# A change to a kernel

A Trainium2 kernel in Tile. Each change is traced through the code before it is run; then its result is given, and at the end why.

## The inputs

From the reference program:

~~~python
D_MODEL = 1024
BATCH = 1
SEQ = 512
DEPTH = 2
PLE_DIM = 256
GRID_W = 64
EPS = 1e-6
ROPE_THETA = 10000.0
HA = 4
DH_A = 64
DV_A = 2 * DH_A
WIDTH_A = HA * DV_A
QBLK = 128
CB = 512
CONV_W = 31
HC = 8
DC = 64
WIDTH_C = HC * DC
NA_KR = 8
NA_KC = 16
D_FF = int(math.ceil(8 * D_MODEL / 3 / 256) * 256)
COLS = [
    HA * 2 * DH_A,
    HA * 2 * DH_A,
    WIDTH_A,
    2 * CB,
    WIDTH_C,
    WIDTH_C,
    WIDTH_C,
    3 * D_MODEL,
]
SPLITS = list(np.cumsum(COLS)[:-1].tolist())
D_IN = int(sum(COLS))
kernel_name = "hybrid_diffattn_conformer_natten_block"
_drawn_inputs = setup_inputs
def setup_inputs(seed: int = 0) -> dict:
    key = jax.random.key(seed)
    ks = iter(jax.random.split(key, 32))
    L, D = DEPTH, D_MODEL
    def nrm(shape, scale):
        return jax.random.normal(next(ks), shape, jnp.float32) * scale
    def gain(shape):
        return 1.0 + nrm(shape, 0.02)
    return {
        "x": nrm((BATCH, SEQ, D), 1.0),
        "p": nrm((DEPTH, BATCH, SEQ, PLE_DIM), 1.0),
        "norm_mix": gain((L, D)),
        "w_in": nrm((L, D, D_IN), D ** -0.5),
        "lam_q1": nrm((L, DH_A), 0.1),
        "lam_k1": nrm((L, DH_A), 0.1),
        "lam_q2": nrm((L, DH_A), 0.1),
        "lam_k2": nrm((L, DH_A), 0.1),
        "subln_g": gain((L, DV_A)),
        "conv_w": nrm((L, CONV_W, 1, CB), CONV_W ** -0.5),
        "conv_b": nrm((L, CB), 0.02),
        "cln_g": gain((L, CB)),
        "cln_b": nrm((L, CB), 0.02),
        "rpb": nrm((L, HC, 2 * NA_KR - 1, 2 * NA_KC - 1), 0.02),
        "w_br_a": nrm((L, WIDTH_A, D), WIDTH_A ** -0.5),
        "w_br_b": nrm((L, CB, D), CB ** -0.5),
        "w_br_c": nrm((L, WIDTH_C, D), WIDTH_C ** -0.5),
        "w_o": nrm((L, D, D), D ** -0.5),
        "norm_ffn": gain((L, D)),
        "w_ffn_gate": nrm((L, D, D_FF), D ** -0.5),
        "w_ffn_up": nrm((L, D, D_FF), D ** -0.5),
        "w_ffn_down": nrm((L, D_FF, D), D_FF ** -0.5),
        "norm_ple": gain((L, D)),
        "w_ple_in": nrm((L, PLE_DIM, D), PLE_DIM ** -0.5),
        "w_ple_gate": nrm((L, D, D), D ** -0.5),
        "norm_final": gain((D,)),
    }
def setup_inputs(seed=0):
    import zlib
    import numpy as np
    out = dict(_drawn_inputs(seed))
    spreads = {}
    factors = {'norm_mix': 2.743,
     'subln_g': 5.781,
     'conv_b': 3.297,
     'cln_g': 5.805,
     'cln_b': 6.187,
     'rpb': 8.0,
     'norm_ffn': 3.454,
     'norm_ple': 8.0,
     'norm_final': 2.804}
    for name, (base, spread) in spreads.items():
        noise = np.random.default_rng([zlib.crc32(name.encode()), seed]).standard_normal(out[name].shape)
        drawn = base * np.exp(spread * noise) if base else spread * noise
        out[name] = __import__('jax').numpy.asarray(drawn.astype(out[name].dtype))
    for name, factor in factors.items():
        out[name] = (out[name] * factor).astype(out[name].dtype)
    return out
~~~

## The kernel

This version passes the check below. Parts that the changes do not touch are left out, as marked.

~~~python
import math
import numpy as np
import concourse.bass as bass
import concourse.bacc as bacc
import concourse.tile as tile
from concourse import mybir
from concourse.bass_utils import run_bass_kernel_spmd
from concourse.masks import make_identity
F32 = mybir.dt.float32
F32R = mybir.dt.float32r
I32 = mybir.dt.int32
AF = mybir.ActivationFunctionType
ALU = mybir.AluOpType
AX = mybir.AxisListType
PSUM = bass.MemoryType.PSUM
DRAM = bass.MemoryType.DRAM
P = 128
L = 2
S = 512
GW = 64
GR = 8
D = 1024
KD = 8
HA = 4
HC = 8
CB = 512
CON3W = 31
HALO = CON3W // 2
NA_KR = 8
NA_KC = 16
NW = 448
KEYS = ((0, 192), (64, 256), (192, 256), (320, 192))
PLE = 256
DFF = 2816
NFB = DFF // P
PARTS = (range(0, 8), range(8, 15), range(15, 22))
EPS = 1e-6
OFF_QA, OFF_KA, OFF_VA, OFF_GLU = 0, 512, 1024, 1536
OFF_QC, OFF_KC, OFF_VC, OFF_G = 2560, 3072, 3584, 4096
FILL = -1.0e30
PAR_L = 8 + 8 + 8 + 1 + 4 + 4 + 4 + 4 * CON3W
PAR = L * PAR_L + 8
WARM = 8
BG = dict(glu=2, natten=1, values=3, diff=1, gatec=2, branchc=2, gateb=4, mergea=4, mergea2=2)
FIRST = (["v"] * 4 + ["pt"] * 2 + ["y", "b"], ["y"] * 5 + ["pt"] * 2 + ["b"])
EARLY = 6
QUARTERS = (2, 4, 6)
ORDER = (0, 2, 4, 6, 1, 3, 5, 7)
GAP = 144
HIGH = 200
WAIT = 3
SOON = 20
VALW = 2
BACC = dict(dynamic_dma_scratch_size=1024)
def lam_init(i):
    return 0.8 - 0.6 * math.exp(-0.3 * i)
class Net:
# ... lines 58 to 64 left out
        self.live = []
# ... lines 66 to 71 left out
    def run(self, gen):
        e = [self.now, gen, self.phase]
        self.live.append(e)
        self.step(e)
        return e
    def step(self, e):
        ph, self.phase = self.phase, e[2]
        try:
            e[0] = self.now + next(e[1])
            e[2] = self.phase
        except StopIteration:
            self.live.remove(e)
        self.phase = ph
    def tick(self):
        self.now += 1
        for e in list(self.live):
            while e in self.live and e[0] <= self.now:
                self.step(e)
        if self.queue and max(self.free, self.queue[0][0]) <= self.now:
            _, gen, ph, gap = self.queue.pop(0)
            self.free = self.now + gap
            old, self.phase = self.phase, ph
            self.run(gen)
            self.phase = old
    def later(self, gen, delay, gap):
        self.queue.append((self.now + delay, gen, self.phase, gap))
    def drain(self, e):
        while e in self.live:
            self.step(e)
    def chunk(self):
        self.chunks += 1
        if self.chunks % 4 == 0:
            self.tick()
    def ready(self, fn):
        if self.rb is not None:
            fn()
        else:
            self.wait.append((self.phase, fn))
    def nm(self, s):
        self.uid += 1
        return f"{self.phase}_{s}_{self.uid}"
    def sb(self, tag, shape, dt=F32, bufs=None):
        return self.pool.tile(shape, dt, name=self.nm(tag), tag=tag, bufs=bufs or self.bufs[tag])
    def parts_of(self, tag, shape, n, dt=F32):
        t = self.sb(tag, [P, n, *shape], dt)
        return [t[:, k] for k in range(n)]
    def ps(self, tag, shape=(P, 512), dt=F32):
        return self.psum.tile(list(shape), dt, name=self.nm(tag), tag=tag, bufs=self.pbufs[tag])
    def act(self, out, in_, func, table=None, **kw):
        i = self.nc.scalar.activation(out, in_, func, **kw)
        if table is not None:
            if table != self.act_set:
                self.act_prev, self.act_now, self.act_set = self.act_now, [], table
            for q in self.act_prev:
                self.tc.add_manual_dep(
                    i.ins, q,
                    mybir.DependencyInfo(mybir.DependencyClass.NoSync, mybir.DependencyReason.DATA),
                    reason="table",
                )
            self.act_now.append(i.ins.name)
        return i
    def tt(self, out, a, b, op):
        return self.nc.vector.tensor_tensor(out, a, b, op)
    def stt(self, out, a, s, b, op0, op1):
        return self.nc.vector.scalar_tensor_tensor(out, a, s, b, op0, op1)
    def split(self, hi, lo, src):
        self.act(hi, src, AF.Copy)
        return self.tt(lo, src, hi.bitcast(F32), ALU.subtract)
    def weights(self, ap, n):
        with self.tc.high_priority(offset=min(self.w_ahead, self.tc.cur_priority - self.p0)):
            raw = self.sb("wr", [P, 1024])
            hi = self.sb("wh", [P, 1024], F32R)
            lo = self.sb("wl", [P, 1024], F32R)
            self.nc.sync.dma_start(raw[:, :n], ap[:, :n])
            self.low = self.split(hi[:, :n], lo[:, :n], raw[:, :n])
        return hi, lo
    def mm3(self, out, wh, wl, ah, al, first, last):
        mm = self.nc.tensor.matmul
        mm(out, wh, ah, start=first, stop=False)
        mm(out, wh, al, start=False, stop=False)
        mm(out, wl, ah, start=False, stop=last)
    def gemm(self, out, ap, acts, first=True, last=True):
        n = len(acts)
        for o in range(0, n, 8):
            c = min(8, n - o)
            wh, wl = self.weights(ap[:, o * P:(o + c) * P], c * P)
            for k in range(c):
                s = slice(k * P, (k + 1) * P)
                h = self.halves(acts[o + k])
                self.mm3(out, wh[:, s], wl[:, s], h[0], h[1],
                         first and o + k == 0, last and o + k == n - 1)
                self.chunk()
    def pair(self, outs, aps, acts):
        n = len(acts)
        ws = [self.weights(ap, n * P) for ap in aps]
        for ks in (range(n - 1), (n - 1,)):
            for out, (wh, wl) in zip(outs, ws):
                for k in ks:
                    s = slice(k * P, (k + 1) * P)
                    self.mm3(out, wh[:, s], wl[:, s], *self.halves(acts[k]), k == 0, k == n - 1)
                    self.chunk()
    def norm(self, sq, n, waits, done, spread=True, eps=None):
        nc = self.nc
        yield waits[0]
        st = self.ps("tr", (P, 4, P))
        for c in range(4):
            nc.tensor.transpose(st[:, c, :], sq[:, c * P:(c + 1) * P], self.ident)
        with self.tc.high_priority(offset=min(200, self.tc.cur_priority - self.p0) if n == D and self.p0 is not None else 0):
            sm = self.sb("sm", [P, 4])
            nc.vector.tensor_reduce(out=sm, in_=st, op=ALU.add, axis=AX.X)
            ms = self.sb("sm", [P, 4])
            if eps is None:
                nc.vector.tensor_scalar(ms, sm, 1.0 / n, EPS, ALU.mult, ALU.add)
            else:
                self.stt(ms, sm, 1.0 / n, eps, ALU.mult, ALU.add)
            col = self.sb("rc", [P, 4])
            nc.gpsimd.tensor_tensor(col, ms, self.power, ALU.pow)
        yield waits[1]
        bc = self.ps("tr", (P, 4, P))
        for c in range(4):
            nc.tensor.transpose(bc[:, c, :], col[:, c:c + 1].to_broadcast([P, P]), self.ident)
        bc = bc.rearrange("p a b -> p (a b)")
        done(col, self.spread(bc) if spread else bc)
    def rows(self, col, rb):
        self.col, self.rb = col, rb
        wait, self.wait = self.wait, []
        for ph, fn in wait:
            old, self.phase = self.phase, ph
            fn()
            self.phase = old
        if self.xin:
            self.renorm = self.run(self.scaled(self.xin))
            self.xin = None
    def scaled(self, xs):
        for k, x in enumerate(xs):
            yield 1
            self.tt(x, x, self.rb, ALU.mult)
            self.hs.append(self.operand(x, self.par(self.i, "mix", k), "h"))
    def main_norm(self, sq, waits=(2, 2), x=None):
        self.col = self.rb = None
        self.xin, self.hs = x, []
        self.run(self.norm(sq, D, waits, self.rows))
    def spread(self, bc):
        r = self.sb("rb", [P, 512])
        self.act(r, bc, AF.Copy)
        return r
    def operand(self, x, g, h):
        if h == "b":
            h = self.sb(h, [P, 512], F32R), self.sb(h, [P, 512], F32R)
        elif isinstance(h, str):
            h = self.sb(h, [P, 2, 512], F32R)
        hi, lo = self.halves(h)
        self.act(hi, x, AF.Copy, scale=g)
        self.low_x = self.stt(lo, x, g, hi.bitcast(F32), ALU.mult, ALU.subtract)
        return h
    def halves(self, h):
        return h if isinstance(h, tuple) else (h[:, 0, :], h[:, 1, :])
    def norm_chunk(self, k, x, g, tag, st):
        if k == KD - 1:
            self.sumsq(k, x, st)
        h = self.operand(x, g, tag)
        if k < KD - 1:
            self.sumsq(k, x, st)
        return h
    def sumsq(self, k, x, st):
        if k == 0:
            st.append(self.sb("ss", [P, 512]))
            self.act(st[0], x, AF.Square)
        else:
            q = self.sb("t", [P, 512])
            self.act(q, x, AF.Square)
            self.tt(st[0], st[0], q, ALU.add)
    def build(self):
        nc, tc, a = self.nc, self.tc, self.a
        self.bufs = dict(wr=3, wh=3, wl=3, h=8, qk=2, kh=2, v=4, pt=2, y=5, z=5, x=4, t=7, rp=4,
                         e=4, a=3, r=2, rb=1, ss=1, sm=8, rc=4, b=2, s=8)
        self.bg, self.w_ahead = BG, 400
        self.pbufs = dict(mm=3, sc=2, tr=2, av=1)
        with tc.tile_pool(name="sb", bufs=1) as self.pool, \
                tc.tile_pool(name="ps", bufs=1, space=PSUM) as self.psum, \
                tc.tile_pool(name="dr", bufs=1, space=DRAM) as dram:
            xs = dram.tile([KD, P, 512], F32, name="xs")
            self.pis = dram.tile([KD, P, 512], F32, name="pis")
# ... lines 255 to 263 left out
        self.parts = self.sb("par", [P, PAR], bufs=1)
# ... lines 265 to 267 left out
        head = self.sb("a", [P, KD + P])
# ... lines 269 to 273 left out
        for _ in range(WARM):
# ... lines 275 to 280 left out
        self.first = [self.ps(tag) for tag in ("mm", "mm", "mm", "sc")]
        h, st = [], []
# ... lines 283 to 311 left out
    def opening_products(self, hi, lo, ah, al):
        mm = self.nc.tensor.matmul
        cols = [slice(m * P, m * P + P) for m in range(len(self.first))]
        for m, ps in enumerate(self.first):
            mm(ps, hi[:, cols[m]], ah, start=True, stop=False)
            if m == 0:
                mm(ps, lo[:, cols[m]], ah, start=False, stop=False)
        for m, ps in enumerate(self.first):
            mm(ps, hi[:, cols[m]], al, start=False, stop=False)
        for m, ps in enumerate(self.first[1:], 1):
            mm(ps, lo[:, cols[m]], ah, start=False, stop=False)
    def small(self):
        for tag in ("ident", "ones"):
            self.sb(tag, [P, P], bufs=1)
        for tag in ("onesr", "zeror"):
            self.sb(tag, [P, P], F32R, bufs=1)
        for tag, n in (("b", 512), ("s", 12), ("sm", 8), ("rc", 4)):
            self.sb(tag, [P, n])
        for tag, n in (("lam", 2 * L), ("nlam", L), ("subg", L), ("power", 4)):
            self.sb(tag, [P, n], bufs=1)
        self.sb("gap", [P, GAP], bufs=1)
    def par(self, i, name, k=0):
        off = {"mix": 0, "ffn": 8, "ple": 16, "sub": 24, "cb": 25, "lg": 29, "lb": 33, "cw": 37}
        c = L * PAR_L + k if name == "fin" else i * PAR_L + off[name] + k
        return self.parts[:, c:c + 1]
    def consts(self):
        nc, a = self.nc, self.a
# ... lines 339 to 367 left out
    def layer(self, i, h, xsrc, xs):
        self.i, self.h = i, h
        zs, cs = [], []
        self.todo = self.taps(zs, cs)
        self.glu(zs)
        if i == 0:
            self.lambdas()
        yc, ya, yb = [], [], []
        sn, sd = {}, {}
        self.natten_in(0, sn, yc)
        self.drain(self.renorm)
        self.h = self.hs
        self.natten_v(sn)
        last = self.glu_last(zs)
        self.natten_in(1, sn, yc)
        next(last)
        self.natten_in(2, sn, yc)
        next(last)
        self.natten_in(3, sn, yc)
        acc, gb = [], []
        self.diff_in(0, sd, ya)
        self.diff_v(0, sd)
        self.diff_in(1, sd, ya)
        self.gate_c(acc, 0)
        self.diff_in(2, sd, ya)
        self.diff_v(1, sd)
        self.diff_in(3, sd, ya)
        for m in range(1, KD):
            self.gate_c(acc, m)
        for m in range(2):
            self.gate_b(gb, m, AF.Copy, None)
        for g in acc + gb:
            self.act(g, g, AF.Sigmoid, table="sigmoid")
        self.branch_c(acc, yc)
        for m in range(2, 4):
            self.gate_b(gb, m, AF.Sigmoid, "sigmoid")
        self.merge_a(ya, acc)
        conv = self.run(self.conv(cs, yb))
        pairs = self.inputs()
        for m in range(4, KD):
            self.gate_b(gb, m, AF.Sigmoid, "sigmoid")
            for n in ((0, 1), (2,), (3,), ())[m - 4]:
                self.input_block(pairs, n)
        self.drain(conv)
        mg = self.merge_b(yb, acc, gb)
        ws = self.pair_weights(4)
        x, h = self.w_o(mg, xsrc)
# ... lines 415 to 417 left out
    def proj(self, col0, tag="mm"):
        if self.first:
            return self.first.pop(0)
        ps = self.ps(tag)
        self.gemm(ps, self.a["w_in"][self.i, col0 // P], self.h)
        return ps
    def glu(self, zs):
        self.phase = "glu"
        if not self.first:
            self.first = [self.ps("mm") for _ in range(2)]
            self.pair(self.first, [self.a["w_in"][self.i, (OFF_GLU + o) // P] for o in (CB, 0)], self.h)
        nc = self.nc
        for j in range(3):
            sg, ta = self.sb("t", [P, 512]), self.sb("t", [P, 512])
            z = self.sb("z", [P, GW + 2 * HALO, GR])
            zs.append(z)
            pg = self.proj(OFF_GLU + CB + j * P, "sc" if self.i == 0 and j == 2 else "mm")
            def gate(pg=pg, sg=sg):
                self.tt(sg, pg, self.rb, ALU.mult)
                self.act(sg, sg, AF.Sigmoid, table="sigmoid")
            self.ready(gate)
            pa = self.proj(OFF_GLU + j * P)
            def value(j=j, pa=pa, sg=sg, ta=ta, z=z):
                self.tt(ta, pa, self.rb, ALU.mult)
                zc = self.gated(z, ta, sg)
                if j:
                    self.background(zc, self.bg["glu"])
            self.ready(value)
    def gated(self, z, a, g):
        nc = self.nc
        zc = self.tt(z[:, HALO:HALO + GW, :].rearrange("p a b -> p (a b)"), a, g, ALU.mult)
        nc.vector.memset(z[:, 0:HALO, 0:1], 0.0)
        nc.vector.memset(z[:, HALO + GW:, GR - 1:GR], 0.0)
        nc.vector.tensor_copy(z[:, 0:HALO, 1:GR], z[:, GW:GW + HALO, 0:GR - 1])
        nc.vector.tensor_copy(z[:, HALO + GW:, 0:GR - 1], z[:, HALO:2 * HALO, 1:GR])
        return zc
    def glu_last(self, zs):
        self.phase = "glu"
        sg = self.sb("t", [P, 512])
        z = self.sb("z", [P, GW + 2 * HALO, GR])
        self.act(sg, self.proj(OFF_GLU + CB + 3 * P), AF.Sigmoid, table="sigmoid")
        yield
        self.phase = "glu"
        self.gated(z, self.proj(OFF_GLU + 3 * P), sg)
        zs.append(z)
        yield
    def taps(self, zs, cs):
        for j, z in enumerate(zs):
            zf = z.rearrange("p a b -> p (a b)")
            c = self.sb("z", [P, 512])
            cs.append(c)
            for d in range(CON3W):
                w = self.par(self.i, "cw", j * CON3W + d)
# ... lines 471 to 476 left out
    def background(self, after, n):
        ph, self.phase = self.phase, "conv"
        for _ in range(n):
            i = next(self.todo, None)
            if i is not None:
                self.tc.add_manual_dep(
                    i.ins, after.ins.name,
                    mybir.DependencyInfo(mybir.DependencyClass.NoSync, mybir.DependencyReason.DATA),
                    reason="background")
        self.phase = ph
    def conv(self, cs, ys):
        self.phase = "conv"
        nc, i = self.nc, self.i
        for _ in self.todo:
            pass
        sm = self.sb("ss", [P, 512])
        self.tt(sm, cs[0], cs[1], ALU.add)
        self.tt(sm, sm, cs[2], ALU.add)
        self.tt(sm, sm, cs[3], ALU.add)
        hi, lo = (self.sb("rp", [P, 512], F32R) for _ in range(2))
        self.split(hi, lo, sm)
        yield 2
        mu = self.ps("tr")
        nc.tensor.matmul(mu, self.ones_r, hi, start=True, stop=False)
        nc.tensor.matmul(mu, self.ones_r, lo, start=False, stop=True)
        st = []
        for j, c in enumerate(cs):
            self.stt(c, mu, -1.0 / CB, c, ALU.mult, ALU.add)
            self.sumsq(j, c, st)
        def done(col, rb):
            for j, c in enumerate(cs):
                self.tt(c, c, rb, ALU.mult)
                sg = self.sb("t", [P, 512])
                self.act(sg, c, AF.Sigmoid, table="sigmoid",
                         scale=self.par(i, "lg", j), bias=self.par(i, "lb", j))
                self.nc.vector.tensor_scalar(c, c, self.par(i, "lg", j), self.par(i, "lb", j),
                                             ALU.mult, ALU.add)
                if j % 2 == 0:
                    two = self.parts_of("qk", [2, 512], 2, F32R)
                y = two[j % 2]
                self.tt(c, c, sg, ALU.mult)
                self.split(y[:, 0, :], y[:, 1, :], c)
                ys.append(y)
        yield from self.norm(st[0], CB, (3, 1), done)
    def values(self, ap, parts):
        mm = self.nc.tensor.matmul
        accs = [self.ps("mm", (P, 2, 256)) for _ in range(2)]
        for o in range(0, KD, 4):
            wh, wl = self.weights(ap[:, o * 256:(o + 4) * 256], 1024)
            both = [(k, t) for k in range(o, o + 4) for t in range(4)]
            if o == 0:
                both.sort(key=lambda kt: kt[1] // 2)
            for n, (k, t) in enumerate(both):
                s = slice((k - o) * 256, (k - o + 1) * 256)
                out = accs[t // 2][:, t % 2, :]
                ts = slice(t * P, (t + 1) * P)
                mm(out, self.h[k][:, 0, ts], wh[:, s], start=k == 0 and t % 2 == 0,
                   stop=False, skip_group_check=True)
                mm(out, self.h[k][:, 0, ts], wl[:, s], start=False, stop=False,
                   skip_group_check=True)
                mm(out, self.h[k][:, 1, ts], wh[:, s], start=False,
                   stop=k == KD - 1 and t % 2 == 1, skip_group_check=True)
                if n % 2:
                    self.chunk()
        vs = []
        for acc in accs:
            v = self.sb("v", [P, 2, 512], F32R)
            for t in range(2):
                for hi, lo, a in parts(v[:, t], acc[:, t]):
                    self.split(hi, lo, a)
            vs.append(v)
        return vs
    def natten_in(self, pr, st, ys):
        self.phase = "natten"
        st4 = self.sb("qk", [P, 4, 512], F32R)
        k2 = self.sb("x", [P, 2, 512], F32R)
        for s, off in enumerate((OFF_QC, OFF_KC)):
            ps = self.proj(off + pr * P)
            f = 1.0 if s else 0.125
            nat, low = self.sb("kh", [P, 512], F32R), self.sb("t", [P, 512], F32R)
            if pr == 0:
                t = low.bitcast(F32)
                self.stt(t, ps, f, self.rb, ALU.mult, ALU.mult)
                ps, f = t, 1.0
            self.act(nat, ps, AF.Copy, scale=f)
            self.background(self.stt(low, ps, f, nat.bitcast(F32), ALU.mult, ALU.subtract),
                            self.bg["natten"])
            self.stack(nat, low, st4[:, 2 * s:2 * s + 2], k2 if s else None)
        ys.append(self.sb("y", [P, 2, 512], F32R))
        for u in range(2):
            self.later(self.natten_unit(pr, u, st4, k2, st, ys[pr]), 6 if pr == 3 else 5 if pr else 11, 2)
    def stack(self, nat, low, one, two):
        for n, part in enumerate((nat, low)):
            for st, r in ((one, 64 * n), (two, 64 - 64 * n)):
                for u in range(2):
                    if st is not None:
                        self.nc.sync.dma_start(st[r:r + 64, u].bitcast(F32),
                                               part[64 * u:64 * u + 64].bitcast(F32))
    def natten_v(self, st):
        self.phase = "natten"
        mm = self.nc.tensor.matmul
        accs = [self.ps(t) for t in ("mm", "mm", "av", "sc")]
        for o in range(0, KD, 2):
            wh, wl = self.weights(self.a["w_vc"][self.i][:, o * 512:(o + 2) * 512], 1024)
            self.background(self.low, self.bg["values"])
            for k in (o, o + 1):
                s = slice((k - o) * 512, (k - o + 1) * 512)
                for t, out in enumerate(accs):
                    hi, lo = (a[:, t * P:(t + 1) * P] for a in self.halves(self.h[k]))
                    mm(out, hi, wh[:, s], start=k == 0, stop=False)
                    mm(out, hi, wl[:, s], start=False, stop=False)
                    mm(out, lo, wh[:, s], start=False, stop=k == KD - 1)
                    self.chunk()
        vs = [self.sb("v", [P, 4, 4, 64], F32R) for _ in range(3)]
        ends = [self.sb("x", [P, 4, 4, 64], F32R) for _ in range(2)]
        for t in (0, 3, 1, 2):
            acc = accs[t]
            a = acc.rearrange("p (a u c) -> p a u c", u=2, c=64)
            for r in range(2):
                if t + r in (0, 4):
# ... lines 597 to 599 left out
                w = w[o:o + 64]
                self.split(w[:, :, 0::3], w[:, :, 1:3], a[64 * r:64 * r + 64])
        for r, w in enumerate(ends):
            self.nc.sync.dma_start(w[64 - 64 * r:P - 64 * r].bitcast(F32), w[64 * r:64 * r + 64].bitcast(F32))
        st["v"] = [w.rearrange("p a b c -> p (a b c)") for w in (*vs, *ends)]
    def natten_unit(self, pr, u, st4, k2, st, y):
        nc, i = self.nc, self.i
        mm = nc.tensor.matmul
        head = 2 * pr + u
# ... lines 609 to 616 left out
        for half, b in enumerate(bs):
# ... lines 618 to 637 left out
        for qt, e in enumerate(es):
            self.act(e, e, AF.Copy, scale=m[:, 8 + qt:9 + qt])
        yield WAIT
        at = lambda t: slice(t * P, (t + 1) * P)
# ... lines 642 to 648 left out
        with sooner():
            self.split(p12[:, 0], p12[:, 1], pt.rearrange("p a b -> p (a b)"))
        pt = self.ps("tr", (P, 4, P))
        turn(pt[:, 0], es[2][:, P:])
# ... lines 653 to 658 left out
        with sooner():
            self.split(p3[:, 0], p3[:, 1], pt[:, :256])
            self.split(pe[:64], pe[64:], pt[:64, 256:])
        yield VALW
        vs = [v[:, head * P:head * P + P] for v in st["v"]]
        av = self.ps(("av", "mm")[u])
        def values(c, v, p, first=False, last=False):
            mm(av[:, c], v, p, start=first, stop=last, skip_group_check=True)
        for k in range(2):
            values(slice(0, 256), vs[0], p12[:, k, :256], first=k == 0)
        for k in range(2):
            values(slice(256, 512), vs[2], p3[:, k])
        for k in range(2):
            values(slice(128, 384), vs[1], p12[:, k, 256:])
        values(at(0), vs[3], pe[:, :P])
        values(at(3), vs[4], pe[:, P:], last=True)
        rs, ro = (slice(0, 64), slice(64, P))[::-1 if u else 1]
        self.split(y[rs, 0], y[rs, 1], av[rs])
        self.tt(y[rs, 1], y[rs, 1].bitcast(F32), av[ro], ALU.add)
    def gate_c(self, acc, m):
        self.phase = "gatec"
        ps = self.proj(OFF_G + 2 * D + m * P)
        if m % 2 == 0:
            acc += self.parts_of("x", [512], 2)
        self.background(self.act(acc[m], ps, AF.Copy), self.bg["gatec"])
    def branch_c(self, acc, ys):
        self.phase = "branchc"
        for m in range(KD):
            ps = self.ps("mm")
            self.gemm(ps, self.a["w_br_c"][self.i, m], ys)
            self.background(self.tt(acc[m], acc[m], ps, ALU.mult), self.bg["branchc"])
    def merge_a(self, ys, acc):
        self.phase = "mergea"
        for m in range(KD):
            ps = self.proj(OFF_G + m * P)
            g = self.sb("t", [P, 512])
            self.background(self.act(g, ps, AF.Sigmoid, table="sigmoid"), self.bg["mergea"])
            pb = self.ps("mm")
            self.gemm(pb, self.a["w_br_a"][self.i, m], ys)
            self.tt(g, g, pb, ALU.mult)
            self.background(self.tt(acc[m], acc[m], g, ALU.add), self.bg["mergea2"])
    def gate_b(self, gs, m, func, table):
        self.phase = "gateb"
        ps = self.proj(OFF_G + D + m * P)
        if m % 2 == 0:
            gs += self.parts_of("v", [512], 2)
        self.background(self.act(gs[m], ps, func, table=table), self.bg["gateb"])
    def merge_b(self, ys, acc, gs):
        self.phase = "mergeb"
        out = []
        for m in range(KD):
            pb = self.ps("mm")
            self.gemm(pb, self.a["w_br_b"][self.i, m], ys)
            self.tt(gs[m], gs[m], pb, ALU.mult)
            self.tt(acc[m], acc[m], gs[m], ALU.add)
            mg = self.sb("y" if m < 5 else "v", [P, 2, 512], F32R)
            self.split(mg[:, 0, :], mg[:, 1, :], acc[m])
            out.append(mg)
        return out
    def scores(self, out, st4, k2, u, qs, ks):
        for n, st in enumerate((st4[:, 2 + u], k2[:, u])):
            self.nc.tensor.matmul(out, st4[:, u, qs], st[:, ks], start=n == 0, stop=n == 1)
    def diff_in(self, head, st, ys):
        self.phase = "diff"
        if head == 0:
            st["tabs"] = []
            for t in range(2):
                c = self.sb("r", [P, 512])
                self.nc.sync.dma_start(c, self.a["rope"][t])
                st["tabs"].append(c)
        st4 = self.sb("qk", [P, 4, 512], F32R)
        k2 = self.sb("x", [P, 2, 512], F32R)
        for s, off in enumerate((OFF_QA, OFF_KA)):
            ps = self.proj(off + head * P)
            raw, rot = self.sb("rp", [P, 512]), self.sb("rp", [P, 512])
            self.act(raw, ps, AF.Copy, scale=1.0 if s else 0.125)
            for b in range(4):
                o = b ^ 1
                self.nc.sync.dma_start(rot[32 * b:32 * b + 32], raw[32 * o:32 * o + 32])
            self.background(self.tt(raw, raw, st["tabs"][0], ALU.mult), self.bg["diff"])
            self.tt(rot, rot, st["tabs"][1], ALU.mult)
            self.tt(raw, raw, rot, ALU.add)
            nat, low = self.sb("kh", [P, 512], F32R), raw.bitcast(F32R)
            self.split(nat, low, raw)
            self.stack(nat, low, st4[:, 2 * s:2 * s + 2], k2 if s else None)
        box = dict(s0=self.sb("sm", [P, 4]))
        for qt in range(4):
            self.later(self.diff_unit(head, qt, st4, k2, st, box, ys), 6 if head else 7, 2)
    def diff_v(self, g, st):
        self.phase = "diff"
        st["v", g] = self.values(self.a["w_va"][self.i, g], lambda v, a: ((v[:, 0:256], v[:, 256:512], a),))
    def diff_unit(self, head, qt, st4, k2, st, box, ys):
        nc, i = self.nc, self.i
        half, t = qt // 2, qt % 2
        box[qt] = self.probs(st4, k2, qt, box["s0"])
        if t == 0:
            return
        yield 3
        ats = [box[2 * half], box[2 * half + 1]]
        pps = []
        for kp in range(2):
            pt = self.ps("tr", (P, 2, 256))
            for u in range(2):
                for t in range(2):
                    kc = 2 * kp + u
                    nc.tensor.transpose(pt[:, u, t * P:(t + 1) * P],
                                        ats[t][:, kc * P:(kc + 1) * P], self.ident)
            pp = self.sb("pt", [P, 2, 2, 256], F32R)
            self.split(pp[:, 0], pp[:, 1], pt)
            pps.append(pp)
        yield 2
        if half == 0:
            box["av"] = self.ps("av")
        av = box["av"]
        cs = slice((head % 2) * P, (head % 2) * P + P)
        for kp in range(2):
            for u in range(2):
                v = st["v", head // 2][kp][:, u].rearrange("p (a b) -> p a b", a=2)
                self.mm3(av[:, half * 256:half * 256 + 256], v[:, 0, cs], v[:, 1, cs],
                         pps[kp][:, 0, u], pps[kp][:, 1, u], kp * 2 + u == 0, kp * 2 + u == 3)
        if half == 0:
            return
        eps = self.sb("sm", [P, 4])
        self.stt(eps, box["s0"], EPS, box["s0"], ALU.mult, ALU.mult)
        o = self.sb("t", [P, 512])
        sq = self.sb("ss", [P, 512])
        self.act(sq, av, AF.Square)
        self.act(o, av, AF.Copy, scale=self.subg[:, i:i + 1])
        def done(col, bc):
            self.tt(o, o, bc, ALU.mult)
            y = self.sb("y", [P, 2, 512], F32R)
            self.split(y[:, 0, :], y[:, 1, :], o)
            ys.append(y)
        yield from self.norm(sq, P, (1, 2), done, spread=False, eps=eps)
    def probs(self, st4, k2, qt, s0):
        nc, i = self.nc, self.i
        qs = slice(qt * P, (qt + 1) * P)
        m = self.sb("s", [P, 10])
        es = []
        for u in range(2):
            sc = self.ps("sc")
            self.scores(sc, st4, k2, u, qs, slice(0, 512))
            nc.vector.tensor_reduce(out=m[:, u:u + 1], in_=sc, op=ALU.max, axis=AX.X, negate=True)
            e = self.sb("e" if u else "a", [P, 512])
            self.act(e, sc, AF.Exp, table="exp", bias=m[:, u:u + 1],
                     accum_out=m[:, 3:4] if u else s0[:, qt:qt + 1])
            es.append(e)
        nc.vector.reciprocal(m[:, 4:5], m[:, 3:4])
        self.stt(m[:, 5:6], m[:, 4:5], self.nlam[:, i:i + 1], s0[:, qt:qt + 1],
                 ALU.mult, ALU.mult)
        self.stt(es[0], es[1], m[:, 5:6], es[0], ALU.mult, ALU.add)
        return es[0]
    def w_o(self, mg, xsrc):
        self.phase = "wo"
        xs, h, st, self.four = [], [], [], []
        self.zs = [self.parts_of("z", [2, 256], 2, F32R) for _ in range(4)]
        for m in range(KD):
# ... lines 816 to 819 left out
            if m == 0:
                both = [self.ps("mm") for _ in range(2)]
                self.pair(both, self.a["w_o"][self.i, 0:2], mg)
            if m < 2:
                ps = both[m]
            else:
                ps = self.ps("mm")
# ... lines 827 to 865 left out
    def seven(self, wg, wu, bs, tags, spare, md, first, fb):
# ... lines 867 to 869 left out
            g, a22 = self.sb("wr", [P, 1024]), self.sb("r", [P, 512])
# ... lines 871 to 880 left out
            def halve(hi, lo, src, names):
                i = self.split(hi, lo, src)
                for q, name in enumerate(names):
                    c = slice(q * 512, q * 512 + 512)
                    ws[name] = (hi[:, c], lo[:, c])
                return i
            wide = lambda: (self.sb("wh", [P, 1024], F32R), self.sb("wl", [P, 1024], F32R))
# ... lines 888 to 890 left out
            low = halve(self.sb("kh", [P, 512], F32R), self.sb("a", [P, 512], F32R), a22, ("a22",))
# ... lines 892 to 898 left out
        A, C, Q = (self.ps(t, (P, 2, 256)) for t in tags)
        def product(out, w, b, first):
            wh, wl = ws[w]
            mm = nc.tensor.matmul
            for k in range(4):
                c = slice(k * P, k * P + P)
                bh, bl = bs[k][b]
                mm(out, wh[:, c], bh, start=first and k == 0, stop=False, skip_group_check=True)
                mm(out, wh[:, c], bl, start=False, stop=False, skip_group_check=True)
                mm(out, wl[:, c], bh, start=False, stop=k == 3, skip_group_check=True)
            self.chunk2()
# ... lines 910 to 913 left out
        head = fb == 0
# ... lines 915 to 941 left out
        def rest(then):
            i = self.act(gg, gg, AF.Silu, table="silu")
            if then is not None:
                self.behind(i, then)
            self.tt(gg, gg, uu, ALU.mult)
            self.held = self.split(*self.halves(md), gg.rearrange("p a b -> p (a b)"))
        self.pending.append(rest)
    def behind(self, i, then):
        self.tc.add_manual_dep(
            i.ins, then.ins.name,
            mybir.DependencyInfo(mybir.DependencyClass.NoSync, mybir.DependencyReason.DATA),
            reason="order",
        )
    def flush(self, then=None):
        while self.pending:
            self.pending.pop(0)(then)
    def chunk2(self):
        self.halfs += 1
        if self.halfs % 2 == 0:
            self.tick()
# ... lines 962 to 965 left out
        st, hn, bs = [], [], self.four
# ... lines 967 to 980 left out
            two = [self.ps(("mm", "sc")[fb % 2 == 0]) for _ in range(2)]
# ... lines 982 to 986 left out
                    ps = self.ps("mm")
# ... lines 988 to 998 left out
    def inputs(self):
        self.phase = "pin"
        pairs = []
        for k in range(2):
            r = self.sb("t", [P, 512])
            self.nc.sync.dma_start(r, self.a["pT"][self.i, k])
            hi, lo = self.sb("e", [P, 512], F32R), self.sb("e", [P, 512], F32R)
            self.split(hi, lo, r)
            pairs.append((hi, lo))
        return pairs
    def input_block(self, pairs, m):
        self.phase = "pin"
        ps = self.ps("sc")
        self.gemm(ps, self.a["w_pi"][self.i, m], pairs)
        o = self.sb("t", [P, 512])
        self.act(o, ps, AF.Copy)
        self.nc.sync.dma_start(self.pis[m], o)
    def pair_weights(self, m):
        self.phase = "pin"
        nc = self.nc
        raw = self.sb("t", [P, 2, 256])
        hi, lo = self.sb("kh", [P, 2, 256], F32R), self.sb("a", [P, 2, 256], F32R)
        with self.tc.high_priority(offset=min(self.w_ahead, self.tc.cur_priority - self.p0)):
            for b in range(2):
                nc.sync.dma_start(raw[:, b], self.a["w_pi"][self.i, m + b])
            self.split(hi, lo, raw)
        return hi, lo
    def input_pair(self, ws, pairs, m):
        self.phase = "pin"
        hi, lo = ws
# ... lines 1029 to 1038 left out
    def embedded(self, m):
        t = self.sb("a", [P, 512])
        self.nc.sync.dma_start(t, self.pis[m])
        return t
# ... lines 1043 to 1046 left out
        hn, st = [], []
# ... lines 1048 to 1052 left out
                pg = self.ps("mm")
            if m == 0:
                nxt = self.ps("mm")
# ... lines 1056 to 1060 left out
            def gate(pg=pg, g=g):
                self.tt(g, pg, self.rb, ALU.mult)
                self.act(g, g, AF.Sigmoid, table="sigmoid")
# ... lines 1064 to 1069 left out
            def rest(m=m, pi=pi, g=g):
                self.tt(g, g, pi, ALU.mult)
                self.tt(x[m], x[m], g, ALU.add)
                if last:
                    hn.append(self.sb("h", [P, 512]))
                    self.act(hn[m], x[m], AF.Copy, scale=self.par(0, "fin", m))
                    self.sumsq(m, x[m], st)
                else:
                    nc.sync.dma_start(xs[m], x[m])
                    hn.append(self.norm_chunk(m, x[m], self.par(i + 1, "mix", m), FIRST[1][m], st))
# ... lines 1080 to 1083 left out
        self.main_norm(st[0], (3, 2), x=x)
        return hn
    def gains(self):
        o = self.ps("tr", (P, 2, P))
        for u in range(2):
            g = self.par(0, "fin", KD - 2 + u)
            self.nc.tensor.transpose(o[:, u], g.to_broadcast([P, P]), self.ident)
        self.gain = self.sb("b", [P, 2 * P])
        self.act(self.gain, o.rearrange("p a b -> p (a b)"), AF.Copy)
    def final(self, h, x, pairs, hn, most):
        nc, i, mm = self.nc, self.i, self.nc.tensor.matmul
        def side_by_side(src, k0, n):
            raw = self.sb("wr", [P, n, 2, P])
            hi, lo = self.sb("wh", [P, n, 2 * P], F32R), self.sb("wl", [P, n, 2 * P], F32R)
            with self.tc.high_priority(offset=self.w_ahead):
                for b in range(2):
                    nc.sync.dma_start(raw[:, :, b], src[KD - 2 + b][:, k0 * P:(k0 + n) * P]
                                      .rearrange("p (a b) -> p a b", b=P))
                self.split(hi, lo, raw.rearrange("p a b c -> p a (b c)"))
            return [(hi[:, k], lo[:, k]) for k in range(n)]
# ... lines 1104 to 1107 left out
        def products(out, ws, acts, t, ks):
            ts = slice(t * P, (t + 1) * P)
            for k in ks:
                hi, lo = self.halves(acts[k])
                a, z = k == 0, k == len(acts) - 1
                mm(out, hi[:, ts], ws[k][0], start=a, stop=False)
                mm(out, hi[:, ts], ws[k][1], start=False, stop=False)
                mm(out, lo[:, ts], ws[k][0], start=False, stop=z)
        def turn(tag, src, t):
            o = self.ps(tag, (P, 4, P))
            for u, a in enumerate(src):
                nc.tensor.transpose(o[:, u], a[:, t * P:(t + 1) * P], self.ident)
            return o.rearrange("p a b -> p (a b)")
# ... lines 1121 to 1152 left out
        def inputs(t):
            pis.append(self.ps("sc", (P, 256)))
            products(pis[t], wi, pairs, t, range(2))
        def chunks(t):
            pair.append(turn("tr", (hn[4], hn[5], x[0], x[1]), t))
        pis = []
        for t in range(4):
            pg = self.ps("mm", (P, 256))
# ... lines 1161 to 1169 left out
            if t == 1:
                sums = self.ps("mm", (P, 4))
                for c in range(4):
                    mm(sums[:, c:c + 1], most[:, c * P:(c + 1) * P], self.ones[:, 0:1],
                       start=True, stop=True)
                part = self.sb("sm", [P, 4])
                nc.vector.tensor_scalar(part, sums, 1.0 / D, EPS, ALU.mult, ALU.add)
# ... lines 1177 to 1190 left out
                store(t - 1)
        for t in (2, 3):
            low.append(turn(places[t], hn[0:4], t))
            store(t)
        return None
def _halves(w):
    b = _blocks(w).reshape(L, NFB, P, KD, P)
    return np.ascontiguousarray(b[:, :, :, ORDER]).reshape(L, NFB, P, D)
def _blocks(w):
    k, m = w.shape[-2:]
    lead = w.shape[:-2]
    n = len(lead)
    w = w.reshape(*lead, k // P, P, m // P, P)
    w = w.transpose(*range(n), n + 2, n + 1, n, n + 3)
    return np.ascontiguousarray(w).reshape(*lead, m // P, P, (k // P) * P)
def _vblocks(w):
    w = w.reshape(L, KD, P, 2, 256).transpose(0, 3, 2, 1, 4)
    return np.ascontiguousarray(w).reshape(L, 2, P, KD * 256)
def _wide(w):
    w = w.reshape(L, KD, P, 512).transpose(0, 2, 1, 3)
    return np.ascontiguousarray(w).reshape(L, P, KD * 512)
def _cols(v):
    v = v.reshape(-1, v.shape[-1])
    return v.reshape(v.shape[0], -1, P).transpose(2, 0, 1).reshape(P, -1)
def _token_order():
    t = np.arange(S)
    return (t % GR) * GW + t // GR
def _rope_tables():
    inv = np.float32(1.0) / (10000.0 ** (np.arange(0, 64, 2) / 64)).astype(np.float32)
    ang = np.arange(S, dtype=np.float32)[:, None] * inv[None, :]
    ang = np.concatenate([ang, ang], axis=-1)
    cos, sin = np.cos(ang), np.sin(ang)
    sin[:, :32] = -sin[:, :32]
    n = _token_order()
    return np.ascontiguousarray(
        np.stack([np.concatenate([c[n].T, c[n].T], axis=0) for c in (cos, sin)])).astype(np.float32)
def _bias_tiles(rpb):
    t = np.arange(S)
    w, r = t // GR, t % GR
    cs = np.clip(w - NA_KC // 2, 0, GW - NA_KC)
    out = np.full((L, HC, 2, P, NW), FILL, dtype=rpb.dtype)
    for qt in range(4):
        q = np.arange(qt * P, (qt + 1) * P)
        k0, n = KEYS[qt]
        k = np.arange(n) + k0
        ro = r[k][None, :] - r[q][:, None] + NA_KR - 1
        co = w[k][None, :] - w[q][:, None] + NA_KC - 1
        ok = (w[k][None, :] >= cs[q][:, None]) & (w[k][None, :] < cs[q][:, None] + NA_KC)
        part = out[:, :, qt // 2, :, NW - n if qt % 2 else 0:NW if qt % 2 else n]
        part[...] = np.where(ok, rpb[:, :, np.where(ok, ro, 0), np.where(ok, co, 0)], part)
    return np.ascontiguousarray(out)
def _first(w):
    c = [OFF_GLU + (0 if m % 2 else CB) + m // 2 * P for m in range(4)]
    w = np.concatenate([w[:, o:o + P] for o in c], axis=1)
    return np.ascontiguousarray(w).reshape(KD, P, 4 * P)
def _layout(v):
    n = _token_order()
    f = {k: np.asarray(a) for k, a in v.items()}
    w_in = f["w_in"]
    par = []
    for i in range(L):
        par += [_cols(f["norm_mix"][i]), _cols(f["norm_ffn"][i]), _cols(f["norm_ple"][i]),
                _cols(f["subln_g"][i]), _cols(f["conv_b"][i]), _cols(f["cln_g"][i]),
                _cols(f["cln_b"][i]),
                f["conv_w"][i, :, 0, :].reshape(CON3W, 4, P).transpose(2, 1, 0).reshape(P, -1)]
    par.append(_cols(f["norm_final"]))
    lam = np.stack([np.stack([f["lam_q1"], f["lam_q2"]]), np.stack([f["lam_k1"], f["lam_k2"]])])
    w_0 = _first(w_in[0])
    return {
        "xT": np.ascontiguousarray(f["x"][0][n].T).reshape(KD, P, S),
        "pT": np.ascontiguousarray(f["p"][:, 0][:, n].transpose(0, 2, 1)).reshape(L, 2, P, S),
        "par": np.ascontiguousarray(np.concatenate(par, axis=1)),
        "lam": np.ascontiguousarray(np.broadcast_to(lam.reshape(1, 2, 2 * L * 64), (P, 2, 2 * L * 64))),
        "rope": _rope_tables(),
        "bias": _bias_tiles(f["rpb"]),
        "head": np.ascontiguousarray(np.concatenate([_cols(f["norm_mix"][0]), w_0[0, :, :P]], axis=1)),
        "w_0": w_0,
        "w_in": _blocks(w_in),
        "w_va": _vblocks(w_in[:, :, OFF_VA:OFF_VA + 512]),
        "w_vc": _wide(w_in[:, :, OFF_VC:OFF_VC + 512]),
        "w_br_a": _blocks(f["w_br_a"]),
        "w_br_b": _blocks(f["w_br_b"]),
        "w_br_c": _blocks(f["w_br_c"]),
        "w_o": _blocks(f["w_o"]),
        "w_fg": _halves(f["w_ffn_gate"]),
        "w_fu": _halves(f["w_ffn_up"]),
        "w_fd": _blocks(f["w_ffn_down"]),
        "w_pi": _blocks(f["w_ple_in"]),
        "w_pg": _blocks(f["w_ple_gate"]),
    }
def kernel(**inputs):
    arrays = _layout(inputs)
    nc = bacc.Bacc("TRN2", target_bir_lowering=False, num_devices=1, **BACC)
    a = {n: nc.dram_tensor(n, x.shape, mybir.dt.from_np(x.dtype), kind="ExternalInput").ap()
         for n, x in arrays.items()}
    a["out"] = nc.dram_tensor("out", (S, D), F32, kind="ExternalOutput").ap()
    with tile.TileContext(nc) as tc:
        Net(nc, tc, a).build()
    r = run_bass_kernel_spmd(nc, [arrays], core_ids=[0])
    o = r.results[0]["out"].reshape(S, D)
    out = np.empty((1, S, D), dtype=o.dtype)
    out[0][_token_order()] = o
    return out
~~~

## The check

Each version is built for the chip and then run in the instruction-level simulator with its race detector on. The run must end, and the outputs must be finite and agree with the reference within bounds. A version can fail by a data race, a semaphore race, a deadlock, NaN or inf, wrong values, a read of memory that it has not written, or a refusal by the build. The simulator fills memory that was never written with NaN and refuses most reads of bytes that still belong to an earlier tile. Tile gives a tile its slot at its first write; tiles of one tag take their slots in the order in which the code first writes them, while other ready work may be reordered; a deadlock over slots is found when the kernel is built.

## Change 1, to the kernel above

~~~diff
--- before.py
+++ after.py
@@ -389,8 +389,8 @@
         self.diff_v(0, sd)
         self.diff_in(1, sd, ya)
         self.gate_c(acc, 0)
+        self.diff_v(1, sd)
         self.diff_in(2, sd, ya)
-        self.diff_v(1, sd)
         self.diff_in(3, sd, ya)
         for m in range(1, KD):
             self.gate_c(acc, m)
@@ -518,32 +518,23 @@
                 self.split(y[:, 0, :], y[:, 1, :], c)
                 ys.append(y)
         yield from self.norm(st[0], CB, (3, 1), done)
-    def values(self, ap, parts):
+    def values(self, ap, half):
         mm = self.nc.tensor.matmul
-        accs = [self.ps("mm", (P, 2, 256)) for _ in range(2)]
-        for o in range(0, KD, 4):
-            wh, wl = self.weights(ap[:, o * 256:(o + 4) * 256], 1024)
-            both = [(k, t) for k in range(o, o + 4) for t in range(4)]
-            if o == 0:
-                both.sort(key=lambda kt: kt[1] // 2)
-            for n, (k, t) in enumerate(both):
-                s = slice((k - o) * 256, (k - o + 1) * 256)
-                out = accs[t // 2][:, t % 2, :]
-                ts = slice(t * P, (t + 1) * P)
-                mm(out, self.h[k][:, 0, ts], wh[:, s], start=k == 0 and t % 2 == 0,
-                   stop=False, skip_group_check=True)
-                mm(out, self.h[k][:, 0, ts], wl[:, s], start=False, stop=False,
-                   skip_group_check=True)
-                mm(out, self.h[k][:, 1, ts], wh[:, s], start=False,
-                   stop=k == KD - 1 and t % 2 == 1, skip_group_check=True)
-                if n % 2:
+        accs = [self.ps("mm") for _ in range(2)]
+        for o in range(0, KD, 2):
+            wh, wl = self.weights(ap[:, o * 512:(o + 2) * 512], 1024)
+            for k in (o, o + 1):
+                s = slice((k - o) * 512, (k - o + 1) * 512)
+                for t, out in enumerate(accs):
+                    hi, lo = (a[:, (2 * half + t) * P:(2 * half + t + 1) * P] for a in self.halves(self.h[k]))
+                    mm(out, hi, wh[:, s], start=k == 0, stop=False)
+                    mm(out, hi, wl[:, s], start=False, stop=False)
+                    mm(out, lo, wh[:, s], start=False, stop=k == KD - 1)
                     self.chunk()
         vs = []
         for acc in accs:
             v = self.sb("v", [P, 2, 512], F32R)
-            for t in range(2):
-                for hi, lo, a in parts(v[:, t], acc[:, t]):
-                    self.split(hi, lo, a)
+            self.split(v[:, 0], v[:, 1], acc)
             vs.append(v)
         return vs
     def natten_in(self, pr, st, ys):
@@ -700,7 +691,9 @@
     def gate_b(self, gs, m, func, table):
         self.phase = "gateb"
         ps = self.proj(OFF_G + D + m * P)
-        if m % 2 == 0:
+        if m == 0:
+            gs += [self.sb("kh", [P, 512]) for _ in range(2)]
+        elif m % 2 == 0:
             gs += self.parts_of("v", [512], 2)
         self.background(self.act(gs[m], ps, func, table=table), self.bg["gateb"])
     def merge_b(self, ys, acc, gs):
@@ -743,10 +736,10 @@
             self.stack(nat, low, st4[:, 2 * s:2 * s + 2], k2 if s else None)
         box = dict(s0=self.sb("sm", [P, 4]))
         for qt in range(4):
-            self.later(self.diff_unit(head, qt, st4, k2, st, box, ys), 6 if head else 7, 2)
+            self.later(self.diff_unit(head, qt, st4, k2, st, box, ys), 6 if head else 9, 2)
     def diff_v(self, g, st):
         self.phase = "diff"
-        st["v", g] = self.values(self.a["w_va"][self.i, g], lambda v, a: ((v[:, 0:256], v[:, 256:512], a),))
+        st["v", g] = self.values(self.a["w_va"][self.i], g)
     def diff_unit(self, head, qt, st4, k2, st, box, ys):
         nc, i = self.nc, self.i
         half, t = qt // 2, qt % 2
@@ -770,10 +763,10 @@
         if half == 0:
             box["av"] = self.ps("av")
         av = box["av"]
-        cs = slice((head % 2) * P, (head % 2) * P + P)
+        cs = slice(head * P, head * P + P)
         for kp in range(2):
             for u in range(2):
-                v = st["v", head // 2][kp][:, u].rearrange("p (a b) -> p a b", a=2)
+                v = st["v", kp][u]
                 self.mm3(av[:, half * 256:half * 256 + 256], v[:, 0, cs], v[:, 1, cs],
                          pps[kp][:, 0, u], pps[kp][:, 1, u], kp * 2 + u == 0, kp * 2 + u == 3)
         if half == 0:
@@ -1203,9 +1196,6 @@
     w = w.reshape(*lead, k // P, P, m // P, P)
     w = w.transpose(*range(n), n + 2, n + 1, n, n + 3)
     return np.ascontiguousarray(w).reshape(*lead, m // P, P, (k // P) * P)
-def _vblocks(w):
-    w = w.reshape(L, KD, P, 2, 256).transpose(0, 3, 2, 1, 4)
-    return np.ascontiguousarray(w).reshape(L, 2, P, KD * 256)
 def _wide(w):
     w = w.reshape(L, KD, P, 512).transpose(0, 2, 1, 3)
     return np.ascontiguousarray(w).reshape(L, P, KD * 512)
@@ -1266,7 +1256,7 @@
         "head": np.ascontiguousarray(np.concatenate([_cols(f["norm_mix"][0]), w_0[0, :, :P]], axis=1)),
         "w_0": w_0,
         "w_in": _blocks(w_in),
-        "w_va": _vblocks(w_in[:, :, OFF_VA:OFF_VA + 512]),
+        "w_va": _wide(w_in[:, :, OFF_VA:OFF_VA + 512]),
         "w_vc": _wide(w_in[:, :, OFF_VC:OFF_VC + 512]),
         "w_br_a": _blocks(f["w_br_a"]),
         "w_br_b": _blocks(f["w_br_b"]),
~~~

### Trace

**Step 1, the hunks in order.**
- `layer`: `diff_v(1)` now stands before `diff_in(2)`.
- `values`: two `mm` banks of (P, 512), four weight tiles of 1024 columns, tokens `2*half+t`, and one split per bank into `v` [P, 2, 512].
- `gate_b`: gates 0 and 1 go to two `kh` tiles; gates 2 to 7 keep `v` pairs.
- `diff_in`: head 0's unit delay goes from 7 to 9.
- `diff_v`: passes all of `w_va[i]` and the half.
- `diff_unit`: `cs` is `head*P`, and the value tile is `st["v", kp][u]`.
- Layout: `_vblocks` is removed, and `w_va` is built by `_wide`.

**Step 2, layout and product.** `_wide` gives (L, P, 8*512), so `w_va[i]` is [P, 4096] and columns k*512 to k*512+511 hold K-block k. For o=0 the slice is 0:1024, with k=0 in 0:512 and k=1 in 512:1024. At o=6 it is 3072:4096, for k=6 and 7. The stationary operand is h[k] at tokens (2*half+t)*128, so the output is 128 tokens by 512 features. That is 2 KiB, one bank. Start falls at k=0 over the whole bank and stop at k=7. Both were set per half bank before; the Trainium skill (PSUM page) says a first matmul clears the written bits of its whole bank, and here each bank holds one group. This closes.

**Step 3, consumer.** `st["v", kp][u]` covers tokens 128*(2kp+u), which equals `kc` of the transposes. `v[:, 0, cs]` is the high part and `v[:, 1, cs]` the low part, as `self.split(v[:, 0], v[:, 1], acc)` wrote them. Head 3 takes columns 384:512. Every value slice is 128 by 128, as before.

**Step 4, is `st["v", 1]` set before head 0 reads it?** A tick comes every 4 chunks and a full projection is 8 chunks, 2 ticks. New `values` has 4*2*2 = 16 chunks, 4 ticks, the same as before. From the end of `diff_in(0)`: diff_v(0) 4, diff_in(1) 4, gate_c(0) 2, diff_v(1) 4. The key exists after tick 14. Unit qt=0 starts at 9 and qt=1 at 11; `yield 3` leads to 14 and `yield 2` to 16. It reads at 16, after 14. With a delay of 7 the read would have come at 14, inside the loop; 9 closes this.

**Step 5, a clock.** Let natten_in(0) start at 0. It ends at 4, natten_v at 12, natten_in(1) at 16, glu at 18, natten_in(2) at 22, glu at 24, natten_in(3) at 28. Then come diff_in(0) 32, diff_v(0) 36, diff_in(1) 40, gate_c(0) 42, diff_v(1) 46, diff_in(2) 50, diff_in(3) 54, gate_c(1..7) 68, gate_b(0) 70, gate_b(1) 72, branch_c 80, gate_b(2) 82. Diff units start at 41, 43, 45, 47; 49 to 55; 57 to 63; 65, 67, 69, 71.

**Step 6, `v` slots (4).** Natten holds three until its last unit. D0 takes the fourth; D1, D2 and D3 need the natten three. Can the `mm` tag close a cycle? D1's bank is held until natten ends, and diff_v(1) now takes the other two `mm` banks from 42. A natten unit with u=1 also takes an `mm` bank. If the last one came after 42 in the code, three banks would wait for tiles that it must release. The last unit (pr=3, u=1) is queued at 28 with delay 6 and gap 2, so it starts at 36; `WAIT` 3 and `VALW` 2 put its bank at 41, ahead of 42. That holds on the printed yields with one tick to spare. Part of natten_unit is left out, and any yield there is not guessed.

**Step 7, `v` after that.** D0 to D3 now live until head 3's last products: 71+3+2 = 76. Gate_b(0) writes at 70, which is why gates 0 and 1 left `v`. Gate_b(2) writes at 82, after 76. Gates 2, 4 and 6 take three slots. Merge_b m=5 takes the fourth, m=6 the slot of gates 2 and 3, and m=7 that of gates 4 and 5, whose last use is at m=5. No cycle.

**Step 8, `kh` (2 slots).** The last earlier users are `nat` of diff_in(3), released by their stack DMAs. Does anything between gate_b(0) and merge_b take `kh`? Conv uses ss, rp, qk, t and z, and its norm sm, rc and rb; inputs use e and t; merge_a uses t. The next printed user is `pair_weights`, after merge_b, which takes one `kh` tile and so waits for one of gates 0 and 1, last read at m=0 and m=1. Its raising in priority does not change tag order, and its raw `t` tile comes after every `t` that merge_b's inputs need. The tiles are [P, 512] of 4 bytes, the usual `kh` size. Each is first written whole by its Copy and then by Sigmoid in place.

**Step 9, other tags moved by the two ticks.** `x`: gate_c(4) writes at 62 and needs head 2's k2, read until 63; gate_c(6) at 66 needs head 3's, read until 71. Two `mm` banks may be held by gates 6 and 7, but diff units use only sc, tr and av and the third bank serves gate_b, whose Copy goes to `kh`. No cycle. `qk`: diff_in(3) needs head 1's scores, up to 55, which need no tile held by diff_in(3).

**Step 10, activation tables and `ys`.** Head 3's last Exp is emitted at 71, and the sigmoid batch follows at 72; the manual edges go only to activations emitted before, so they stay one-way in code order. Head 3's `y` is appended at 71+3+2+1+2 = 79; merge_a's product reads the list at 86, so all four entries exist.

**Step 11, space and ordering.** No buffer count grows. `_vblocks` has no caller left. Every access in SBUF and PSUM goes through pool tiles, so dependencies are tracked; no semaphore is hand-written.

**Step 12, weighing.** Values, indices and key timing agree. The riskiest access is the earlier pair of `mm` banks in diff_v(1); the queue delay of 6 with `WAIT` and `VALW` places the last natten bank just before it. The forecast is a pass, with a slot deadlock as the remaining possibility.

Verdict before the run: it passes the check (chance of passing: 77 in 100).

### Result

The version passed the check. It also gave the right result on a Trainium2 chip.

## Why change 1 passed

A near version deadlocked:

~~~text
DeadlockException: Deadlock detected!
Tile ffn_r_899_4695 (needed by I-4699, InstDMACopy from kernel.py::868) is waiting for a slot of tag 'r' of pool 'sb' (bufs=2); all of that tag's slots are held by diff_r_239_1315, diff_r_240_1317.
Tile diff_v_300_1647 (needed by I-1648, InstActivation from kernel.py::121) is waiting for a slot of tag 'v' of pool 'sb' (bufs=4); all of that tag's slots are held by diff_v_299_1644, natten_v_130_697, natten_v_131_698, natten_v_132_699.
Tile natten_mm_339_1841 (needed by I-1842, InstMatmult from kernel.py::657) is waiting for a slot of tag 'mm' of pool 'ps' (bufs=3); all of that tag's slots are held by diff_mm_275_1503, diff_mm_334_1821, diff_mm_335_1822.
[cut]
~~~

From that version to this one:

~~~diff
--- before.py
+++ after.py
@@ -389,7 +389,7 @@
         self.diff_v(0, sd)
         self.diff_in(1, sd, ya)
+        self.gate_c(acc, 0)
         self.diff_v(1, sd)
         self.diff_in(2, sd, ya)
-        self.gate_c(acc, 0)
         self.diff_in(3, sd, ya)
         for m in range(1, KD):
@@ -692,5 +692,7 @@
         self.phase = "gateb"
         ps = self.proj(OFF_G + D + m * P)
-        if m % 2 == 0:
+        if m == 0:
+            gs += [self.sb("kh", [P, 512]) for _ in range(2)]
+        elif m % 2 == 0:
             gs += self.parts_of("v", [512], 2)
         self.background(self.act(gs[m], ps, func, table=table), self.bg["gateb"])
@@ -735,5 +737,5 @@
         box = dict(s0=self.sb("sm", [P, 4]))
         for qt in range(4):
-            self.later(self.diff_unit(head, qt, st4, k2, st, box, ys), 6 if head else 7, 2)
+            self.later(self.diff_unit(head, qt, st4, k2, st, box, ys), 6 if head else 9, 2)
     def diff_v(self, g, st):
         self.phase = "diff"
~~~

The change could most easily have broken on the `mm` tag, which has three slots. `diff_v(0)`'s second bank stays held until a `v` slot frees. The four `v` slots hold natten's three tiles and the first diff tile, and natten's go only after its last unit, which itself needs an `mm` bank.

The near version's message shows this cycle. `diff_v_300_1647` waits on `natten_v_130_697`, `131` and `132`; `natten_mm_339_1841` waits on `diff_mm_275_1503`, `334` and `335`. Likely 275 is the second bank of `diff_v(0)`, and 334 and 335 are both banks of `diff_v(1)`. Names 336 to 338 fit its first weight load, whose four chunks give one tick, at which the natten bank is requested.

In that version `diff_v(1)` takes its banks at clock 40 and natten's last bank comes at 41. Here `self.gate_c(acc, 0)` stands first: 8 chunks, two ticks. Natten's request at 41 falls inside it and finds the third slot, and `diff_v(1)` asks at 42.

The deciding rule is stated by the check: tiles of one tag are first written in code order. Three slots come from the code; the cycle comes from the message. The `r` line is likely a later wait behind the same cycle.

The trace in hindsight. The forecast was right. Step 6 decided it: natten's bank at 41 against `diff_v(1)` at 42. It did not count `gate_c(0)`'s own bank, which with the held bank of `diff_v(0)` leaves exactly one slot for natten.

Step 2 is false in "Both were set per half bank before": the old start fell only on the `t % 2 == 0` half and the stop only on the `t % 2 == 1` half, once each per bank.

Step 6 rested on left-out lines of `natten_unit`. The message's numbering, 339 after one weight load, agrees with 41, and the pass settles that doubt. Step 4's count holds: the key after 14 ticks, the read at 16. The delay of 7 in this order was not run.

To carry over. When a block that takes several PSUM banks of a shared tag moves earlier in a tick-driven schedule, count the tick of every other request for that tag, and check that the unit whose end frees the block's destination slots gets its bank first.
